# A change to a kernel

A Trainium2 kernel in raw Bass for eight cores. Each change is traced through the code before it is run; then its result is given, and at the end why.

## The inputs

From the reference program:

~~~python
D_MODEL = 1024
BATCH = 8
SEQ = 2048
DEPTH = 1
DEC_BATCH = 128
DEC_SEQ = 1
MIX_WIDTH = 2 * D_MODEL
CONV_CH = MIX_WIDTH // 2
CONV_GROUPS = 16
SHORT_CONV_W = 3
SSM_CH = MIX_WIDTH - CONV_CH
SSM_HEAD_DIM = 64
SSM_HEADS = SSM_CH // SSM_HEAD_DIM
SSM_GROUPS = 2
SSM_STATE = 128
SSM_CONV_W = 4
SSM_CHUNK = 128
XBC_CH = SSM_CH + 2 * SSM_GROUPS * SSM_STATE
IN_COLS = 3 * CONV_CH + SSM_CH + XBC_CH + SSM_HEADS
D_FF = 4 * D_MODEL
ALPHA = (2 * DEPTH) ** 0.25
BETA = (8 * DEPTH) ** -0.25
LN_EPS = 1e-5
RMS_EPS = 1e-5
def setup_inputs(seed: int = 0) -> dict:
    key = jax.random.key(seed)
    ks = jax.random.split(key, 32)
    f32 = jnp.float32
    nrm = lambda k, shape, s: jax.random.normal(k, shape, f32) * s
    dt0 = jnp.exp(jax.random.uniform(ks[20], (DEPTH, SSM_HEADS), f32, np.log(1e-3), np.log(1e-1)))
    return {
        'x_prompt': nrm(ks[0], (BATCH, SEQ, D_MODEL), 1.0),
        'x_sample': nrm(ks[1], (DEC_BATCH, DEC_SEQ, D_MODEL), 1.0),
        'state_conv': nrm(ks[2], (DEPTH, DEC_BATCH, SHORT_CONV_W - 1, CONV_CH), 1.0),
        'state_ssm_conv': nrm(ks[3], (DEPTH, DEC_BATCH, SSM_CONV_W - 1, XBC_CH), 1.0),
        'state_ssm': nrm(ks[4], (DEPTH, DEC_BATCH, SSM_HEADS, SSM_HEAD_DIM, SSM_STATE), 0.1),
        'c_prompt': nrm(ks[5], (BATCH, D_MODEL), 1.0),
        'c_sample': nrm(ks[6], (DEC_BATCH, D_MODEL), 1.0),
        'w_ada': nrm(ks[7], (DEPTH, D_MODEL, 6 * D_MODEL), 0.1 * D_MODEL ** -0.5),
        'b_ada': nrm(ks[8], (DEPTH, 6 * D_MODEL), 0.01),
        'w_in': nrm(ks[9], (DEPTH, D_MODEL, IN_COLS), D_MODEL ** -0.5),
        'conv_w': nrm(ks[10], (DEPTH, SHORT_CONV_W, CONV_CH), SHORT_CONV_W ** -0.5),
        'conv_norm_w': 1.0 + nrm(ks[11], (DEPTH, CONV_CH), 0.02),
        'ssm_conv_w': nrm(ks[12], (DEPTH, SSM_CONV_W, XBC_CH), SSM_CONV_W ** -0.5),
        'ssm_conv_b': nrm(ks[13], (DEPTH, XBC_CH), 0.01),
        'dt_bias': dt0 + jnp.log(-jnp.expm1(-dt0)),
        'a_log': jnp.log(jax.random.uniform(ks[14], (DEPTH, SSM_HEADS), f32, 1.0, 16.0)),
        'd_skip': 1.0 + nrm(ks[15], (DEPTH, SSM_HEADS), 0.02),
        'ssm_norm_w': 1.0 + nrm(ks[16], (DEPTH, SSM_CH), 0.02),
        'w_out': nrm(ks[17], (DEPTH, MIX_WIDTH, D_MODEL), BETA * MIX_WIDTH ** -0.5),
        'ln1_g': 1.0 + nrm(ks[18], (DEPTH, D_MODEL), 0.02),
        'ln1_b': nrm(ks[19], (DEPTH, D_MODEL), 0.01),
        'w_up': nrm(ks[21], (DEPTH, D_MODEL, D_FF), D_MODEL ** -0.5),
        'w_down': nrm(ks[22], (DEPTH, D_FF, D_MODEL), BETA * D_FF ** -0.5),
        'ln2_g': 1.0 + nrm(ks[23], (DEPTH, D_MODEL), 0.02),
        'ln2_b': nrm(ks[24], (DEPTH, D_MODEL), 0.01),
    }
~~~

## The kernel

This version passes the check below. Parts that the changes do not touch are left out, as marked.

~~~python
import numpy as np
from contextlib import ExitStack
import concourse.bass as bass
import concourse.mybir as mybir
from concourse.bass_utils import run_bass_kernel_spmd
F32 = mybir.dt.float32
BF16 = mybir.dt.bfloat16
AF = mybir.ActivationFunctionType
ALU = mybir.AluOpType
AX = mybir.AxisListType
T = 2048
NS = 16
NTOK = T + NS
ALPHA = 2.0 ** 0.25
LN_EPS = 1e-5 / (ALPHA * ALPHA)
RMS_EPS = 1e-5
NSLOT = 5
# ... lines 18 to 20 left out
V_BADA, V_CW, V_CNW, V_SCW, V_SCB = 0, 48, 72, 80, 128
V_L1G, V_L1B, V_L2G, V_L2B = 140, 148, 156, 164
V_DCH, V_ALCH, V_DTBCH, V_SNWCH = 172, 180, 188, 196
# ... lines 24 to 28 left out
def bc(ap, shape):
    return ap.broadcast_to(shape)
def mm(pe, out, pairs):
    last = None
    for i, (l, m) in enumerate(pairs):
        last = pe.matmul(out, lhsT=l, rhs=m, start=(i == 0), stop=(i == len(pairs) - 1))
    return last
def heads(ap):
    return ap.rearrange("p (h x) -> p h x", x=64)
def build_program():
    nc = bass.Bass("TRN2", target_bir_lowering=False)
    din = lambda n, sh: nc.dram_tensor(n, sh, F32, kind="ExternalInput").ap()
    dout = lambda n, sh: nc.dram_tensor(n, sh, F32, kind="ExternalOutput").ap()
    xT_d = din("xT", [4, 128, 4096])
    xsT_d = din("xsT", [128, 8 * NS])
    cT_d = din("cT", [128, 8 * 17])
# ... lines 45 to 50 stand in the diff
    cst_d = din("consts", [128, NC_])
    yT_d = dout("yT", [4, 128, 4096])
    ysT_d = dout("ysT", [128, 8 * NS])
# ... lines 54 to 56 left out
    ncs_d = dout("ncs", [128, 8 * NS * 2])
    nscs_d = dout("nscs", [128, 12 * NS * 3])
    nss_d = dout("nss", [NS, 128, 1024])
    bc_d = nc.dram_tensor("bc_rows", [NS, 512], F32, kind="Internal").ap()
    with ExitStack() as es:
        sem = lambda n: es.enter_context(nc.semaphore(n))
        sb = lambda n, sh, dt=F32: es.enter_context(nc.sbuf_tensor("s_" + n, sh, dt))
# ... lines 64 to 67 left out
        vecs = sb("vecs", [128, NV])
        cst = sb("cst", [128, NC_])
        mod = sb("mod", [128, 48, 17])
        cTf = sb("cTf", [128, 8, 17])
        cTb = sb("cTb", [128, 8, 17], BF16)
# ... lines 73 to 76 left out
        DI = sb("DI", [128, 8, 128], BF16)
# ... lines 78 to 82 left out
        wdt = sb("wdt", [128, 8, 16], BF16)
        A2 = sb("A2", [128, 8])
        B2 = sb("B2", [128, 8])
# ... lines 86 to 88 left out
        stsc = sb("stsc", [128, 12, NS, 3])
# ... lines 90 to 93 left out
        small = sb("small", [128, 64])
        psum = es.enter_context(nc.psum_tensor("pb", [128, 4096], F32))
        psumb = psum.bitcast(BF16)
        pb = [psum[:, i * 512:(i + 1) * 512] for i in range(8)]
# ... lines 98 to 103 left out
        r2f = lambda off, n: R2[:, off:off + n]
        r2b = lambda off, n: R2b[:, 2 * off:2 * off + n]
# ... lines 106 to 108 left out
        ones = cst[:, C_ONES:C_ONES + 128]
        blocks = []
        def addblk(d):
# ... lines 112 to 118 stand in the diff
                B_XBC.append(addblk(D_XBC + n))
            for _ in range(3 if n < 6 else 1):
                B_ADA.append(addblk(D_ADA + len(B_ADA)))
        B_Z = [addblk(D_Z + c) for c in range(4)]
        B_CONV = [[addblk(D_CONV + 3 * kb + g) for g in range(3)] for kb in range(4)]
        B_OUT = {}
        for cb, h in ((1, 1), (2, 0), (2, 1), (3, 0), (3, 1)):
            B_OUT[cb, h] = addblk(D_OUT + 2 * cb + h)
        B_UP, B_DN = [], []
        for q in range(4):
# ... lines 129 to 138 stand in the diff
        d_out = sem("d_out")
        d_wo = [sem(f"d_wo{i}") for i in range(3)]
        d_x = [sem(f"d_x{i}") for i in range(7)]
        c_act, c_dve = sem("c_act"), sem("c_dve")
        mm_ada, modv, u_act, u_dve, us_ok = sem("mm_ada"), sem("modv"), sem("u_act"), sem("u_dve"), sem("us_ok")
        mm_x, mm_xs, ac0, a_tail, tap, halo, silu, xsc, cs_ok, xcs_ok, l_ns, mm_dt, dts_ok = (
            sem(n) for n in ("mm_x", "mm_xs", "ac0", "a_tail", "tap", "halo", "silu", "xsc", "cs_ok", "xcs_ok", "l_ns", "mm_dt", "dts_ok"))
        p_dt, sp_dve, sp_act, p_cum, ac_act, ac_dve, v_a3, p_a3, a_a3 = (
            sem(n) for n in ("p_dt", "sp_dve", "sp_act", "p_cum", "ac_act", "ac_dve", "v_a3", "p_a3", "a_a3"))
        p_xT, p_bT, p_cb, p_row, p_seg, p_y, p_st, p_z, p_ss = (sem(n) for n in ("p_xT", "p_bT", "p_cb", "p_row", "p_seg", "p_y", "p_st", "p_z", "p_ss"))
        a_xt, a_btok, a_E, a_L, a_sbf, a_th, a_sq, a_rs = (sem(n) for n in ("a_xt", "a_btok", "a_E", "a_L", "a_sbf", "a_th", "a_sq", "a_rs"))
        v_xd, v_m, v_sadd, v_z, v_gate, v_fin, v_s0 = (sem(n) for n in ("v_xd", "v_m", "v_sadd", "v_z", "v_gate", "v_fin", "v_s0"))
        l_xw, l_ce, l_dec = sem("l_xw"), sem("l_ce"), sem("l_dec")
        sm_dve, sm_act, p_sT, a_bx, l_sd, v_st, p_zs, zs_ok, p_sn = (sem(n) for n in ("sm_dve", "sm_act", "p_sT", "a_bx", "l_sd", "v_st", "p_zs", "zs_ok", "p_sn"))
        p_g, p_h, p_b, p_q, a_gcs, a_cB, a_sqc, a_rsc, v_pf, v_cA, v_gb, v_ymc, v_cz, l_ncp, l_ncs = (
            sem(n) for n in ("p_g", "p_h", "p_b", "p_q", "a_gcs", "a_cB", "a_sqc", "a_rsc", "v_pf", "v_cA", "v_gb", "v_ymc", "v_cz", "l_ncp", "l_ncs"))
        mm_o, v_xs, v_dns = (sem(n) for n in ("mm_o", "v_xs", "v_dns"))
        LN = [dict((n, sem(f"{n}{j}")) for n in ("v_x", "a_lsq", "p_mean", "p_msq", "v_stat", "a_rstd", "v_ln", "l_ln", "a_ln", "v_sv")) for j in range(2)]
# ... lines 157 to 166 stand in the diff
        late_ada = lambda c: pb[7][:, 320 + (c - 16 - 6 * grp_of(c)) * 17:337 + (c - 16 - 6 * grp_of(c)) * 17]
        xdt = [R1[:, i * 1024:(i + 1) * 1024] for i in range(2)]
        xTb = R1[:, 2048:3072]
# ... lines 170 to 177 left out
        zs = [r2f(4096 + i * 2048, 2048).rearrange("p (k t) -> p k t", t=256) for i in range(2)]
        sel = r2b(8192, 2048)[0:48, :].rearrange("p (h s) -> p h s", s=128)
        nsel = r2b(9216, 2048)[0:48, :].rearrange("p (h s) -> p h s", s=128)
        Mh = [r2b(10240 + i * 1024, 2048).rearrange("p (h s) -> p h s", s=128) for i in range(2)]
        CE = [r2b(12288 + i * 1024, 2048).rearrange("p (h s) -> p h s", s=128) for i in range(2)]
        Sst, Sbf = r2f(14336, 1024), r2b(15360, 1024)
# ... lines 184 to 206 left out
        Xt.append(R2[:, 16384:16512].rearrange("p (k t) -> p k t", t=NS))
        X1 = lambda kd, t0, n: Xt[t0 // 512][:, kd, t0 % 512:t0 % 512 + n]
        wo3 = [r2b(13312 + i * 1024, 2048).rearrange("p (k c) -> p k c", c=256) for i in range(3)]
# ... lines 210 to 217 left out
        ysTr = ysT_d.rearrange("p (k t) -> p k t", t=NS)
        iters = [(kb, cc, i) for kb in range(4) for cc in range(2) for i in range(5)]
        NI = len(iters)
        sample_at = lambda s: 2 * (s // 5) + (s % 5) // 2 if s < NI and s % 5 in (1, 3) else None
# ... lines 222 to 228 stand in the diff
        for n, b in enumerate(B_Z):
            used_up[b] = (p_zs, 1)
        for kb in range(4):
# ... lines 232 to 249 left out
        h_ready = [[q * 40 + 1 + max(g for g, (f, t) in enumerate(up_order(q)) if t == i) for i in range(5)] for q in range(4)]
        wout = lambda cb, h, kk, cc: (wo3[2 * cb + h] if 2 * cb + h < 3 else wslot(B_OUT[cb, h]))[:, kk, cc * 128:(cc + 1) * 128]
        loaded = lambda b: (d_w[b % NSLOT], 16 * (b // NSLOT + 1))
        wslot = lambda b: ring[b % NSLOT]
        col = lambda b, kk, cc: wslot(b)[:, kk, cc * 128:(cc + 1) * 128]
        def load_blocks(pool, b0, b1):
            for b in range(b0, b1):
                if b >= NSLOT:
                    pool.wait_ge(*used_up[b - NSLOT])
                pool.dma_start(out=wslot(b)[:, :, :], in_=blocks[b]).then_inc(d_w[b % NSLOT], 16)
        def pe_program(pe):
            def modulation(blk0, blk1):
                for c in range(2 * blk0, 2 * blk1):
# ... lines 263 to 274 stand in the diff
                if cc == 0 and h == 0:
                    pe.wait_ge(*loaded(b))
                if n >= 3:
                    pe.wait_ge(tap, 3 * (n - 2))
                    pe.wait_ge(a_tail, n - 2)
                for i in (2 * h, 2 * h + 1):
                    if kx == 0:
                        pe.wait_ge(u_act, 4 * (i + 1))
# ... lines 283 to 290 stand in the diff
                    mm(pe, pb[7][:, kx * 16:(kx + 1) * 16], [(col(b, kk, cc), Uv[:, kk, T:NTOK]) for kk in range(8)]).then_inc(mm_xs, 1)
                if n == 4:
                    pe.wait_ge(d_wdt, 16)
# ... lines 294 to 309 stand in the diff
                    for c in range(8):
                        last = pe.transpose(out=pbb[6][0:48, c * 128:(c + 1) * 128], in_=A3[:, q * 8 + c, :], identity=identb[:])
                    last.then_inc(p_a3, 1)
# ... lines 313 to 327 stand in the diff
                for j in range(4):
                    last = pe.matmul(pb[2][:, j * 128:(j + 1) * 128], lhsT=sel[:, 4 * q + j, :], rhs=acs3[:, c * 128:(c + 1) * 128], start=True, stop=True)
                last.then_inc(p_row, 1)
            def segs(c, q):
# ... lines 332 to 335 left out
                for j in range(4):
                    last = pe.matmul(pb[3][:, j * 128:(j + 1) * 128], lhsT=sel[:, 4 * q + j, :], rhs=acs3[:, c * 128:(c + 1) * 128], start=False, stop=(j == 3))
                last.then_inc(p_seg, 1)
            def gate_proj(c, u):
# ... lines 340 to 345 left out
                pe.wait_ge(*loaded(B_Z[ku]))
                for cc in range(2):
                    last = mm(pe, pb[7][:, cc * 256:(cc + 1) * 256], [(col(B_Z[ku], kk, cc), Uv[:, kk, (c // 2) * 256:(c // 2 + 1) * 256]) for kk in range(8)])
                last.then_inc(p_z, 1)
            def state(m, g):
# ... lines 351 to 353 left out
                mm(pe, pb[6][:, :], [(Btok[m % 2][:, g * 128:(g + 1) * 128], xdtw[m % 2][:, g * 512:(g + 1) * 512])]).then_inc(p_st, 1)
            def out_heads(m, g):
# ... lines 356 to 360 left out
                for kx in range(4 * g, 4 * g + 4):
                    cs = slice((kx % 4) * 128, (kx % 4 + 1) * 128)
                    pe.matmul(pb[4 + g][:, cs], lhsT=DI[:, kx, :], rhs=ymix[:, 8 + kx, m * 128:(m + 1) * 128], start=True, stop=False)
                    for h2 in range(2):
                        h = 2 * kx + h2
                        hs, ps = slice(h * 64, (h + 1) * 64), slice(h2 * 64, (h2 + 1) * 64)
                        pe.matmul(pb[4 + g][ps, cs], lhsT=xdt[m % 2][:, hs], rhs=Mh[m % 2][:, h, :], start=False, stop=False)
                        last = pe.matmul(pb[4 + g][ps, cs], lhsT=Sbf[:, hs], rhs=CE[m % 2][:, h, :], start=False, stop=True)
                last.then_inc(p_y, 1)
            for c in range(18):
                m = c - 1
                if c < 16:
# ... lines 373 to 375 left out
                    for kx in range(8):
                        last = pe.transpose(out=pbb[0][:, kx * 128:(kx + 1) * 128], in_=ymix[:, 8 + kx, ts_], identity=identb[:])
                    last.then_inc(p_xT, 1)
                    if c >= 1:
                        pe.wait_ge(v_m, 4 * c)
# ... lines 381 to 386 stand in the diff
                        last = pe.matmul(pb[1][:, g * 128:(g + 1) * 128], lhsT=BCT[:, g, ts_], rhs=BCT[:, 2 + g, ts_], start=True, stop=True)
                    last.then_inc(p_cb, 1)
# ... lines 389 to 397 left out
                if c >= 3 and c % 2 == 1:
# ... lines 399 to 402 left out
                    for g in range(2):
                        last = mm(pe, pb[7][:, g * 256:(g + 1) * 256], [(onesb[:], sqp[:, 4 * g + kk, :]) for kk in range(4)])
                    last.then_inc(p_ss, 1)
# ... lines 406 to 409 left out
                if c == 16:
                    pe.wait_ge(v_z, 32)
                    for k in range(8):
                        last = mm(pe, pb[7][:, k * 16:(k + 1) * 16], [(col(B_Z[k // 2], kk, k % 2), Uv[:, kk, T:NTOK]) for kk in range(8)])
                    last.then_inc(p_zs, 1)
# ... lines 415 to 422 left out
            for k in range(4):
                last = pe.transpose(out=pb[0][0:16, k * 128:(k + 1) * 128], in_=xcs[:, 8 + k, :], identity=ident)
            last.then_inc(p_sT, 1)
            pe.wait_ge(sm_act, 5)
            pe.wait_ge(v_fin, 64)
            for s in range(NI + 2):
                if s < NI:
                    kb, cc, i = iters[s]
# ... lines 431 to 440 left out
                if 0 <= s - 1 < NI:
                    kb, cc, i = iters[s - 1]
# ... lines 443 to 464 left out
            for p, (t0, n) in enumerate(ORDER1):
                for kd in range(8):
                    cb, cc = divmod(kd, 2)
# ... lines 468 to 475 left out
                    if p == 0 and kd == 3:
                        pe.wait_ge(sm_act, 7)
                        for gr in range(2):
                            last = mm(pe, pb[7][:, gr * 16:(gr + 1) * 16], [(onesb[:], sqs[:, 4 * gr + kk, :]) for kk in range(4)])
# ... lines 480 to 486 left out
            for q in range(4):
                for j, (f, t) in enumerate(up_order(q)):
                    b, cc = B_UP[q][f // 2], f % 2
                    t0, n = TILES[t]
                    g = q * 40 + j
                    if cc == 0 and t == 0:
                        pe.wait_ge(*loaded(b))
# ... lines 494 to 503 left out
                    mm(pe, bank_up(q, j)[:, 0:n], [(col(b, kk, cc), Vv[:, kk, t0:t0 + n]) for kk in range(8)]).then_inc(mm_up, 1)
                    if q == 0 and j == 1:
                        ln_stats(LN[0], 4, ORDER1)
                for j, (kd, t0, n) in enumerate(dn_order(q)):
                    b, cc = B_DN[q][kd // 2], kd % 2
                    g = q * 40 + j
                    if cc == 0 and j in (kd * 5, kd):
                        pe.wait_ge(*loaded(b))
# ... lines 512 to 514 left out
                    mm(pe, bank_dn(q, j)[:, 0:n], [(col(b, kk, cc), HQ[:, kk, t0:t0 + n]) for kk in range(8)]).then_inc(mm_dn, 1)
# ... lines 516 to 518 left out
        def act_program(act):
            A = lambda out, in_, func=AF.Copy, **kw: act.activation(out=out, in_=in_, func=func, **kw)
            act.wait_ge(d_cT, 16)
            A(cTb[:], cTf[:]).then_inc(c_act, 1)
# ... lines 523 to 529 left out
            act.wait_ge(modv, 2)
            for i in range(4):
                act.wait_ge(d_xin[i], 16)
                for kk in range(0, 8, 2):
                    A(Uv[:, kk, i * 512:(i + 1) * 512], xin[i][:, kk, :], AF.Identity, scale=mod[:, 8 + kk, 0:1], bias=mod[:, kk, 0:1]).then_inc(u_act, 1)
            def silu_of(n):
# ... lines 536 to 542 stand in the diff
                act.wait_ge(mm_x, n + 1)
                if n >= 3:
# ... lines 545 to 551 stand in the diff
                if n == 8:
                    act.wait_ge(sp_dve, 1)
                    A(spt[1], spt[0], AF.Abs).then_inc(sp_act, 1)
                    act.wait_ge(sp_act, 1)
# ... lines 556 to 578 stand in the diff
                Q = 4 * c + q
                act.wait_ge(p_row, Q + 1)
                if Q >= 2:
# ... lines 582 to 655 left out
            def sample_bx(j):
# ... lines 657 to 660 left out
                for k in range(8):
                    last = A(T1s[:, k * 128:(k + 1) * 128], BCb[j % 2][:, (k // 4) * 128:(k // 4 + 1) * 128], AF.Copy, scale=xdts[:, k, j:j + 1])
                last.then_inc(a_bx, 1)
            act.wait_ge(v_cz, 2)
            for s in range(NI + 2):
                if s < NI:
                    kb, cc, i = iters[s]
# ... lines 668 to 756 left out
        def dve_program(dve):
            def tt(out, in0, in1, op):
                return dve.tensor_tensor(out=out, in0=in0, in1=in1, op=op)
            def ts(out, in0, s1, s2=None, op0=ALU.mult, op1=None):
                if op1 is None:
                    return dve.tensor_scalar(out=out, in0=in0, scalar1=s1, scalar2=None, op0=op0)
                return dve.tensor_scalar(out=out, in0=in0, scalar1=s1, scalar2=s2, op0=op0, op1=op1)
            def stt(out, in0, s, in1, op0=ALU.mult, op1=ALU.add):
                return dve.scalar_tensor_tensor(out=out, in0=in0, scalar=s, in1=in1, op0=op0, op1=op1)
            dve.wait_ge(d_cst, 16)
            dve.wait_ge(d_vecs, 16)
            for kx in range(8):
                last = ts(DI[:, kx, :], ident, vecs[:, V_DCH + kx:V_DCH + kx + 1])
            last.then_inc(c_dve, 1)
            ts(maskb[:], bc(cst[:, C_MGT:C_MGT + 128].unsqueeze(1), [128, 4, 128]), MASKED).then_inc(c_dve, 1)
            dve.wait_ge(c_act, 6)
            ts(aneg[:], aneg[:], -1.0).then_inc(c_dve, 1)
            ts(anegch[:], anegch[:], -1.0).then_inc(c_dve, 1)
# ... lines 775 to 791 stand in the diff
                src = (pb[7][:, 320:320 + (c1 - c0) * 17].rearrange("p (c x) -> p c x", x=17) if grp
                       else pb[5][:, :].rearrange("p (c x) -> p c x", x=32)[:, :, 0:17])
                tt(mod[:, c0:c1, :], src, bc(vecs[:, V_BADA + c0:V_BADA + c1].unsqueeze(2), [128, c1 - c0, 17]), ALU.add).then_inc(modv, 1)
            mod_bias(0)
            dve.wait_ge(modv, 1)
            ts(mod[:, 8:16, :], mod[:, 8:16, :], 1.0, op0=ALU.add).then_inc(modv, 1)
            dve.wait_ge(modv, 2)
            for i in range(4):
                dve.wait_ge(d_xin[i], 16)
                for kk in range(1, 8, 2):
                    ts(Uv[:, kk, i * 512:(i + 1) * 512], xin[i][:, kk, :], mod[:, 8 + kk, 0:1], mod[:, kk, 0:1], ALU.mult, ALU.add).then_inc(u_dve, 1)
                if i == 0:
                    dve.wait_ge(d_xs, 16)
# ... lines 805 to 826 stand in the diff
                    dve.tensor_copy(out=dtr, in_=pb[6][0:16, 256:272]).then_inc(dts_ok, 1)
                if n == 9:
                    dve.wait_ge(sp_act, 3)
                    ts(spt[0], spt[0], 0.0, op0=ALU.max).then_inc(sp_dve, 1)
                    dve.wait_ge(sp_dve, 2)
                    tt(dtall, spt[0], spt[1], ALU.add).then_inc(sp_dve, 1)
# ... lines 833 to 839 stand in the diff
                    dve.tensor_copy(out=A3[:, :, 0:16], in_=d3(acs)).then_inc(v_a3, 1)
                    dve.wait_ge(v_a3, 1)
                    tt(r1, d3(acs), A3[:, :, 0:16], ALU.subtract).then_inc(v_a3, 1)
                    dve.wait_ge(v_a3, 2)
                    dve.tensor_copy(out=A3[:, :, 16:32], in_=r1).then_inc(v_a3, 1)
                    dve.wait_ge(v_a3, 3)
# ... lines 846 to 868 stand in the diff
                for kx in range(kx0, kx0 + 4):
                    stt(ymix[:, 8 + kx, P * 256:(P + 1) * 256], zs[P % 2][:, kx, :], vecs[:, V_SNWCH + kx:V_SNWCH + kx + 1], rstdp[:, kx // 4, :],
                        ALU.mult, ALU.mult).then_inc(v_fin, 1)
            def gate_silu(c, u):
# ... lines 873 to 877 left out
                stt(zs[(c // 2) % 2][:, 2 * ku:2 * ku + 2, :], th, 1.0, pb[7][:, :].rearrange("p (k t) -> p k t", t=256), ALU.add, ALU.mult).then_inc(v_z, 1)
            def weigh(c, q):
# ... lines 880 to 883 left out
                tt(Mh[c % 2][:, 4 * q:4 * q + 4, :], Lq[q % 2], bc(pb[1][:, (q // 2) * 128:(q // 2 + 1) * 128].unsqueeze(1), [128, 4, 128]), ALU.mult).then_inc(v_m, 1)
            def add_state(m, g):
# ... lines 886 to 888 left out
                tt(half, pb[6][:, :], half, ALU.add).then_inc(v_sadd, 1)
# ... lines 890 to 894 left out
            for c in range(20):
# ... lines 896 to 898 left out
                if c < 16:
# ... lines 900 to 902 left out
                    tt(heads(xdt[c % 2]), heads(pbb[0][:, 0:1024]), bc(dtall[:, c * 16:(c + 1) * 16].unsqueeze(2), [128, 16, 64]), ALU.mult).then_inc(v_xd, 1)
# ... lines 904 to 911 left out
                    weigh(c, 2)
                    weigh(c, 3)
# ... lines 914 to 919 stand in the diff
            dve.wait_ge(p_y, 32)
            dve.wait_ge(p_seg, 64)
            dve.wait_ge(l_xw, 16)
            tt(t13, dts[:], bc(vecs[:, V_DTBCH:V_DTBCH + 8].unsqueeze(2), [128, 8, NS]), ALU.add).then_inc(sm_dve, 1)
            dve.wait_ge(sm_act, 3)
            ts(t1s, t1s, 0.0, op0=ALU.max).then_inc(sm_dve, 1)
            dve.wait_ge(sm_dve, 2)
            tt(k2(dtch), t1s, t2s, ALU.add).then_inc(sm_dve, 1)
            dve.wait_ge(sm_dve, 3)
            tt(dAch, dtch, bc(anegch[:, :].unsqueeze(2), [128, 8, NS]), ALU.mult).then_inc(sm_dve, 1)
            tt(xdts, xcs[:, 0:8, :], dtch, ALU.mult).then_inc(sm_dve, 1)
            def sample_state(j):
# ... lines 932 to 934 left out
                tt(Sj, Sj, T1s, ALU.add).then_inc(v_st, 1)
                dve.wait_ge(v_st, 3 * j + 1)
                tt(T1s.rearrange("p (g k n) -> p g k n", g=2, k=4), Sj.rearrange("p (g k n) -> p g k n", g=2, k=4), bc(C.unsqueeze(2), [128, 2, 4, 128]), ALU.mult).then_inc(v_st, 1)
                dve.wait_ge(v_st, 3 * j + 2)
                dve.tensor_reduce(out=ysm[:, :, j], in_=T1s.rearrange("p (k n) -> p k n", n=128), axis=AX.X, op=ALU.add).then_inc(v_st, 1)
# ... lines 940 to 942 left out
            for s in range(NI + 2):
                if s < NI:
                    kb, cc, i = iters[s]
# ... lines 946 to 1068 left out
            tt(Vv[:, :, T:NTOK], dts[:], mod[:, 24:32, 1:17], ALU.add).then_inc(L["v_sv"], 8)
            for q in range(4):
# ... lines 1071 to 1082 left out
                for j, (kd, t0, n) in enumerate(dn_order(q)):
# ... lines 1084 to 1086 left out
                    if n > NS:
                        stt(X, bank_dn(q, j)[:, 0:n], mod[:, 40 + kd, 0:1], X).then_inc(v_res, 1)
                    else:
                        if g >= 40:
                            dve.wait_ge(v_res, (q - 1) * 40 + 5 * kd + 5)
                        tt(dts[:, kd, :], bank_dn(q, j)[:, 0:n], mod[:, 40 + kd, 1:17], ALU.mult).then_inc(v_dns, 1)
                        dve.wait_ge(v_dns, q * 8 + kd + 1)
                        tt(X, X, dts[:, kd, :], ALU.add).then_inc(v_res, 1)
# ... lines 1095 to 1107 left out
            ln_moments(LN[1], 5, ORDER2)
            ln_shift(LN[1], 5, ORDER2)
            dve.wait_ge(LN[1]["v_stat"], 24)
# ... lines 1111 to 1120 stand in the diff
            pool.wait_ge(u_act, 12)
# ... lines 1122 to 1128 stand in the diff
            for c in range(17):
                m = c - 1
                if c >= 1:
                    if m >= 1:
                        pool.wait_ge(a_sbf, 2 * m)
                    pool.tensor_tensor(out=heads(Sst), in0=heads(Sst), in1=bc(dec[:, m * 16:(m + 1) * 16].unsqueeze(2), [128, 16, 64]), op=ALU.mult).then_inc(l_dec, 1)
                if c < 16:
# ... lines 1136 to 1138 left out
                    pool.tensor_tensor(out=heads(xdtw[c % 2]), in0=heads(xTb), in1=bc(wst[:, c * 16:(c + 1) * 16].unsqueeze(2), [128, 16, 64]), op=ALU.mult).then_inc(l_xw, 1)
                    for q in range(4):
# ... lines 1141 to 1143 left out
                        pool.tensor_tensor(out=CE[c % 2][:, 4 * q:4 * q + 4, :], in0=Eq[q % 2],
                                           in1=bc(BCT[:, 2 + q // 2, c * 128:(c + 1) * 128].unsqueeze(1), [128, 4, 128]), op=ALU.mult).then_inc(l_ce, 1)
# ... lines 1146 to 1152 left out
            for kb in range(4):
                for cc in range(2):
                    k = kb * 2 + cc
                    for j in (2 * k, 2 * k + 1):
                        pool.wait_ge(d_st[j % 2], 16 * (j // 2 + 1))
                        pool.tensor_tensor(out=Stb[j % 2], in0=Stb[j % 2], in1=bc(dAch[:, :, j].unsqueeze(2), [128, 8, 128]), op=ALU.mult).then_inc(l_sd, 1)
# ... lines 1159 to 1165 left out
            def ln_adds(L, p, order):
                n = order[p][1]
                pool.wait_ge(L["v_stat"], 4 * p + 4)
                for kk in range(8):
                    xn = lt1[(8 * p + kk) % 4][:, 0:n]
                    pool.wait_ge(L["v_ln"], 8 * p + kk + 1)
                    pool.tensor_tensor(out=xn, in0=xn, in1=lnmr[p % 2][:, 0:n], op=ALU.add).then_inc(L["l_ln"], 1)
            for p in range(4):
                ln_adds(LN[0], p, ORDER1)
            load_blocks(pool, B_UP[0][0], B_DN[0][0] + 1)
            ln_adds(LN[0], 4, ORDER1)
            load_blocks(pool, B_DN[0][1], len(blocks))
            for p in range(6):
                ln_adds(LN[1], p, ORDER2)
        def sp_program(sp):
            tile_kt = lambda d, i: d[i].rearrange("p (k t) -> p k t", t=512)
            sp.dma_start(out=cTf[:], in_=cT_d.rearrange("p (k j) -> p k j", j=17)).then_inc(d_cT, 16)
# ... lines 1183 to 1192 stand in the diff
            sp.wait_ge(l_ns, 1)
            sp.dma_start(out=nscp_d, in_=nscp_sb[:].rearrange("p a b -> p (a b)")).then_inc(d_out, 16)
            sp.dma_start(out=nscs_d, in_=nscs_sb[:].rearrange("p a b c -> p (a b c)")).then_inc(d_out, 16)
# ... lines 1196 to 1203 left out
            sp.wait_ge(cs_ok, 8)
# ... lines 1205 to 1223 left out
            for i in range(3):
                sp.dma_start(out=Xt[i], in_=tile_kt(xT_d, i)).then_inc(d_x[i], 16)
            for i in range(4):
                if i > 0:
                    sp.wait_ge(mm_o, 34 if i < 3 else 36)
                sp.dma_start(out=Xt[3][:, 2 * i:2 * i + 2, :], in_=tile_kt(xT_d, 3)[:, 2 * i:2 * i + 2, :]).then_inc(d_x[3 + i], 16)
# ... lines 1230 to 1251 left out
def kernel(x_prompt, x_sample, state_conv, state_ssm_conv, state_ssm, c_prompt, c_sample,
# ... lines 1253 to 1261 left out
    vecs = np.zeros((128, NV), np.float32)
    vecs[:, V_BADA:V_BADA + 48] = _fm(b_ada, 48)
    for tap in range(3):
        vecs[:, V_CW + tap * 8:V_CW + tap * 8 + 8] = _fm(conv_w[tap], 8)
    vecs[:, V_CNW:V_CNW + 8] = _fm(conv_norm_w, 8)
    for tap in range(4):
# ... lines 1268 to 1280 left out
    consts = np.zeros((128, NC_), np.float32)
    idx = np.arange(128)
    consts[:, C_ID:C_ID + 128] = np.eye(128, dtype=np.float32)
# ... lines 1284 to 1287 left out
    consts[0:48, C_SEL:C_SEL + 16] = np.tile(np.eye(16, dtype=np.float32), (3, 1))
# ... lines 1289 to 1291 left out
    seq += [in_b[g * 4 + kb][None] for kb in range(4) for g in (1, 2, 0)]
    seq += [out_b[h][cb][None] for cb in range(4) for h in range(2)]
# ... lines 1294 to 1299 stand in the diff
    in_maps = []
    for b in range(8):
        js = slice(16 * b, 16 * b + 16)
        stc = state_conv[0, js]
        stsc = state_ssm_conv[0, js]
        in_maps.append({
            "xT": tiles(x_prompt[b].T),
            "xsT": runs(x_sample[js, 0, :].T),
            "cT": runs(np.concatenate([c_prompt[b:b + 1], c_sample[js]], axis=0).T),
# ... lines 1309 to 1315 stand in the diff
        _CACHE["nc"] = build_program()
    res = run_bass_kernel_spmd(_CACHE["nc"], in_maps, core_ids=list(range(8)))
    R = res.results
    y_prompt = np.stack([R[b]["yT"].reshape(4, 128, 8, 512).transpose(0, 3, 2, 1).reshape(2048, 1024) for b in range(8)]).astype(np.float32)
    y_sample = np.concatenate([R[b]["ysT"].reshape(128, 8, 16).transpose(2, 1, 0).reshape(16, 1024) for b in range(8)], axis=0)[:, None, :].astype(np.float32)
    ncp = np.stack([R[b]["ncp"].reshape(128, 8, 2).transpose(2, 1, 0).reshape(2, 1024) for b in range(8)])[None]
    nscp = np.stack([R[b]["nscp"].reshape(128, 12, 3).transpose(2, 1, 0).reshape(3, 1536) for b in range(8)])[None]
    nsp = np.stack([R[b]["nsp"].reshape(128, 16, 64).transpose(1, 2, 0) for b in range(8)])[None]
    ncs = np.concatenate([R[b]["ncs"].reshape(128, 8, 16, 2).transpose(2, 3, 1, 0).reshape(16, 2, 1024) for b in range(8)], axis=0)[None]
    nscs = np.concatenate([R[b]["nscs"].reshape(128, 12, 16, 3).transpose(2, 3, 1, 0).reshape(16, 3, 1536) for b in range(8)], axis=0)[None]
    nss = np.concatenate([R[b]["nss"].reshape(16, 128, 8, 128).transpose(0, 2, 1, 3).reshape(16, 16, 64, 128) for b in range(8)], axis=0)[None]
    c = lambda a: np.ascontiguousarray(a, dtype=np.float32)
    return (c(y_prompt), c(y_sample), c(ncp), c(nscp), c(nsp), c(ncs), c(nscs), c(nss))
~~~

## The check

Each version is built for the chip and then run in the instruction-level simulator with its race detector on. The run must end, and the outputs must be finite and agree with the reference within bounds. A version can fail by a data race, a semaphore race, a deadlock, NaN or inf, wrong values, a read of memory that it has not written, or a refusal by the build. The simulator fills memory that was never written with NaN and refuses most reads of bytes that still belong to an earlier tile.

## Change 1, to the kernel above

~~~diff
--- before.py
+++ after.py
@@ -45,6 +45,7 @@
     stc_d = din("stc", [128, 8 * NS * 2])
     stsc_d = din("stsc", [128, 12 * NS * 3])
     sts_d = din("sts", [NS, 128, 1024])
+    wada_d = din("wada", [4, 128, 4096])
     wblk_d = din("wblk", [86, 128, 2048])
     wdt_d = din("wdt", [128, 128])
     vecs_d = din("vecs", [128, NV])
@@ -112,7 +113,7 @@
             blocks.append(wblk_d[d].rearrange("p (k c) -> p k c", c=256))
             return len(blocks) - 1
         D_ADA, D_XBC, D_Z, D_CONV, D_OUT, D_MLP = 0, 24, 30, 34, 46, 54
-        B_ADA = [addblk(D_ADA + c) for c in range(8)]
+        B_ADA = [None] * 8
         B_XBC = [addblk(D_XBC)]
         for n in range(1, 7):
             if n < 6:
@@ -129,10 +130,11 @@
             B_UP.append([addblk(D_MLP + 8 * q + i) for i in range(4)])
             B_DN.append([addblk(D_MLP + 8 * q + 4 + i) for i in range(4)])
         SEQ = [(kx, h) for h in range(2) for kx in range(4)] + [(kx, h) for kx in range(4, 12) for h in range(2)]
-        LATE = [1 if n >= 5 and n % 4 else 0 for n in range(24)]
+        LATE = [1 if n >= 5 and n % 4 else 0 for n in range(21)] + [2, 2, 0]
         d_vecs, d_cst, d_cT, d_xs, d_stc, d_stsc, d_wdt = (sem("d_" + n) for n in ("vecs", "cst", "cT", "xs", "stc", "stsc", "wdt"))
         d_w = [sem(f"d_w{i}") for i in range(NSLOT)]
         d_xin = [sem(f"d_xin{i}") for i in range(4)]
+        d_ada = [sem(f"d_ada{i}") for i in range(4)]
         d_st = [sem(f"d_st{i}") for i in range(2)]
         d_bc = [sem(f"d_bc{i}") for i in range(3)]
         d_nss = [sem(f"d_nss{i}") for i in range(2)]
@@ -157,10 +159,12 @@
         mm_up, a_rl, v_h, mm_dn, v_res = sem("mm_up"), sem("a_rl"), sem("v_h"), sem("mm_dn"), sem("v_res")
         xin = [x.rearrange("p (k t) -> p k t", t=512) for x in (R1f[:, 0:4096], R1f[:, 4096:8192], r2f(12320, 4096), R1f[:, 12352:16448])]
         ustmp = xcs[:, 0:8, :]
+        ada0 = r2b(0, 16384).rearrange("p (b k c) -> p b k c", k=8, c=256)
         BCT = r2b(0, 4 * T).rearrange("p (k t) -> p k t", t=T)
         xps = [psum[:, i * 1024:(i + 1) * 1024] for i in range(3)]
         xac = [r2f(4096 + i * 1024, 1024) for i in range(3)]
-        cs1, cs2 = (r2f(7680 + i * 192, 192).rearrange("p (k j) -> p k j", j=NS) for i in range(2))
+        cs1, cs2 = (r2f(11300 + i * 192, 192).rearrange("p (k j) -> p k j", j=NS) for i in range(2))
+        seam = lambda kx, d: small[:, 16 + (kx % 2) * 12 + d * 3:16 + (kx % 2) * 12 + d * 3 + d]
         E16 = r2f(10240, 1024)[0:16, :].rearrange("p (h x) -> p h x", x=64)
         dtr = r2f(11264, 16)[0:16, :]
         grp_of = lambda c: min((c - 16) // 6, 4)
@@ -222,7 +226,7 @@
         taps_before = [sum(2 if i < 4 else 3 for (_, _, i) in iters[:s]) for s in range(NI + 1)]
         full_before = [sum(1 for (_, _, i) in iters[:s] if i < 4) for s in range(NI + 1)]
         used_up = {}
-        for n, b in enumerate(B_ADA):
+        for n, b in list(enumerate(B_ADA))[8:]:
             used_up[b] = (mm_ada, n + 1)
         for n, b in enumerate(B_XBC):
             used_up[b] = (mm_xs, 2 * (n + 1))
@@ -263,12 +267,17 @@
                     b, cc = B_ADA[c // 2], c % 2
                     if cc == 0:
                         pe.wait_ge(*loaded(b))
-                    out = pb[5][:, c * 32:c * 32 + 17] if c < 16 else late_ada(c)
-                    last = mm(pe, out, [(col(b, kk, cc), cTb[:, kk, :]) for kk in range(8)])
+                    last = mm(pe, late_ada(c), [(col(b, kk, cc), cTb[:, kk, :]) for kk in range(8)])
                     if cc == 1:
                         last.then_inc(mm_ada, 1)
             pe.wait_ge(c_act, 1)
-            modulation(0, 8)
+            for n in range(8):
+                if n % 2 == 0:
+                    pe.wait_ge(d_ada[n // 2], 16)
+                for cc in range(2):
+                    c = 2 * n + cc
+                    last = mm(pe, pb[5][:, c * 32:c * 32 + 17], [(ada0[:, n, kk, cc * 128:(cc + 1) * 128], cTb[:, kk, :]) for kk in range(8)])
+                last.then_inc(mm_ada, 1)
             late = 8
             for n, (kx, h) in enumerate(SEQ):
                 b, cc = B_XBC[kx // 2], kx % 2
@@ -283,8 +292,8 @@
                         pe.wait_ge(u_dve, 4 * (i + 1))
                     last = mm(pe, xps[n % 3][:, (i % 2) * 512:(i % 2 + 1) * 512], [(col(b, kk, cc), Uv[:, kk, i * 512:(i + 1) * 512]) for kk in range(8)])
                 last.then_inc(mm_x, 1)
-                if n >= 8 and n % 4 == 1:
-                    pe.wait_ge(modv, 2 + n // 4 - 1)
+                if n >= 8 and n % 4 == 1 or n == 23:
+                    pe.wait_ge(modv, 1 + n // 4 if n < 23 else 7)
                 if h == 1:
                     if kx == 0:
                         pe.wait_ge(us_ok, 2)
@@ -294,16 +303,17 @@
                     for c in range(16):
                         mm(pe, pb[6][:, c * 16:(c + 1) * 16], [(Uv[:, kk, c * 128:(c + 1) * 128], wdt[:, kk, :]) for kk in range(8)])
                     mm(pe, pb[6][0:16, 256:272], [(wdt[:, kk, :], Uv[:, kk, T:NTOK]) for kk in range(8)]).then_inc(p_dt, 1)
-                if n == 10:
+                if n == 12:
                     pe.wait_ge(ac_dve, 1)
                     pe.wait_ge(dts_ok, 1)
                     mm(pe, pb[6][:, 0:256], [(mle, dta)]).then_inc(p_cum, 1)
                     mm(pe, pb[6][:, 256:512], [(ones, dta)]).then_inc(p_cum, 1)
+                if n == 13:
                     for k in range(8):
                         last = pe.matmul(pb[7][:, 192 + k * 16:208 + k * 16], lhsT=E16[:, 2 * k:2 * k + 2, :], rhs=dtr, start=True, stop=True)
                     last.then_inc(mm_dt, 1)
-                if n in (16, 18):
-                    q = (n - 16) // 2
+                if n in (19, 21):
+                    q = (n - 19) // 2
                     pe.wait_ge(v_a3, 5)
                     if q == 1:
                         pe.wait_ge(a_a3, 1)
@@ -313,15 +323,10 @@
                 if LATE[n]:
                     modulation(late, late + LATE[n])
                     late += LATE[n]
-            modulation(late, 24)
             pe.wait_ge(ac_dve, 3)
-            pe.wait_ge(silu, 24)
-            pe.wait_ge(a_tail, 24)
+            pe.wait_ge(silu, 23)
+            pe.wait_ge(a_tail, 23)
             pe.wait_ge(v_s0, 4)
-            pe.wait_ge(modv, 7)
-            pe.wait_ge(a_a3, 2)
-            pe.wait_ge(dts_ok, 2)
-            pe.wait_ge(xsc, 1)
             def rows(c, q):
                 if 4 * c + q >= 1:
                     pe.wait_ge(a_E, 4 * c + q)
@@ -381,6 +386,13 @@
                     for g in range(2):
                         last = pe.transpose(out=pbb[1][:, 512 + g * 128:512 + (g + 1) * 128], in_=BCT[:, g, ts_], identity=identb[:])
                     last.then_inc(p_bT, 1)
+                    if c == 0:
+                        pe.wait_ge(modv, 7)
+                        pe.wait_ge(dts_ok, 2)
+                        pe.wait_ge(xsc, 1)
+                        pe.wait_ge(a_a3, 2)
+                    if c == 7:
+                        pe.wait_ge(silu, 24)
                     gate_proj(c, 0)
                     pe.wait_ge(a_btok, c + 1)
                     for g in range(2):
@@ -536,7 +548,7 @@
                 kx, h = SEQ[n]
                 act.wait_ge(tap, 3 * n + 3)
                 if h == 1:
-                    act.wait_ge(halo, 3 * kx + 3)
+                    act.wait_ge(halo, 6 * kx + 6)
                 out = ymix[:, 8 + kx, h * 1024:(h + 1) * 1024] if kx < 8 else BCT[:, kx - 8, h * 1024:(h + 1) * 1024]
                 A(out, xac[n % 3], AF.Silu, bias=vecs[:, V_SCB + kx:V_SCB + kx + 1]).then_inc(silu, 1)
             for n, (kx, h) in enumerate(SEQ):
@@ -545,7 +557,7 @@
                     act.wait_ge(silu, n - 2)
                 A(xac[n % 3], xps[n % 3], AF.Copy, scale=vecs[:, V_SCW + 36 + kx:V_SCW + 37 + kx]).then_inc(ac0, 1)
                 if h == 0 and kx >= 4:
-                    act.wait_ge(halo, 3 * (kx - 3))
+                    act.wait_ge(halo, 6 * (kx - 3))
                 A(small[:, (kx % 4) * 4:(kx % 4) * 4 + 3] if h == 0 else nscp_sb[:, kx, :], xps[n % 3][:, 1021:1024]).then_inc(a_tail, 1)
                 if n >= 1:
                     silu_of(n - 1)
@@ -556,23 +568,23 @@
                     A(spt[1], spt[1], AF.Exp, scale=-1.0).then_inc(sp_act, 1)
                     act.wait_ge(sp_act, 2)
                     A(spt[1], spt[1], AF.Ln, bias=1.0).then_inc(sp_act, 1)
-                if n == 12:
+                if n == 14:
                     act.wait_ge(p_cum, 2)
                     A(acs, pb[6][:, 0:256]).then_inc(ac_act, 1)
                     A(dec, pb[6][:, 256:512], AF.Exp).then_inc(ac_act, 1)
-                if n == 15:
+                if n == 17:
                     act.wait_ge(ac_dve, 2)
                     A(wst, wst, AF.Exp, scale=-1.0).then_inc(ac_act, 1)
-                if n in (18, 20):
-                    q = (n - 18) // 2
+                if n in (21, 23):
+                    q = (n - 21) // 2
                     act.wait_ge(p_a3, q + 1)
                     A(acs3[:, q * 1024:(q + 1) * 1024], pbb[6][0:48, 0:1024]).then_inc(a_a3, 1)
-            silu_of(23)
             act.wait_ge(mm_xs, 12)
             act.wait_ge(modv, 7)
             A(nscs_sb[:, :, :, 2], pb[7][:, 0:192].rearrange("p (k j) -> p k j", j=NS)).then_inc(xsc, 1)
             act.wait_ge(mm_dt, 1)
             A(dts[:].rearrange("p a b -> p (a b)"), pb[7][:, 192:320]).then_inc(dts_ok, 1)
+            silu_of(23)
             act.wait_ge(cs_ok, 8)
             A(xcs[:], cs1, AF.Silu).then_inc(xcs_ok, 1)
             def exp_rows(c, q):
@@ -775,17 +787,6 @@
             for out, sign in ((sel, 1.0), (nsel, -1.0)):
                 ts(out, bc(cst[0:48, C_SEL:C_SEL + 16].unsqueeze(2), [48, 16, 128]), sign).then_inc(v_s0, 1)
             ts(E16, bc(cst[0:16, C_ID:C_ID + 16].unsqueeze(2), [16, 16, 64]), 1.0).then_inc(c_dve, 1)
-            wb = lambda k: bc(vecs[:, V_SCW + k * 12:V_SCW + k * 12 + 12].unsqueeze(2), [128, 12, NS])
-            dve.wait_ge(d_stsc, 16)
-            tt(cs1, stsc[:, :, :, 0], wb(0), ALU.mult).then_inc(cs_ok, 1)
-            for k in (1, 2):
-                if k == 2:
-                    dve.wait_ge(cs_ok, 3)
-                tt(cs2, stsc[:, :, :, k], wb(k), ALU.mult).then_inc(cs_ok, 1)
-                dve.wait_ge(cs_ok, 2 * k)
-                tt(cs1, cs1, cs2, ALU.add).then_inc(cs_ok, 1)
-            dve.wait_ge(cs_ok, 5)
-            tt(cs1, cs1, bc(vecs[:, V_SCB:V_SCB + 12].unsqueeze(2), [128, 12, NS]), ALU.add).then_inc(cs_ok, 1)
             def mod_bias(grp):
                 dve.wait_ge(mm_ada, (8, 11, 14, 17, 20, 24)[grp])
                 c0, c1 = (0, 16, 22, 28, 34, 40, 48)[grp:grp + 2]
@@ -805,22 +806,28 @@
                     tt(ustmp, xs[:], mod[:, 8:16, 1:17], ALU.mult).then_inc(us_ok, 1)
                     dve.wait_ge(us_ok, 1)
                     tt(Uv[:, :, T:NTOK], ustmp, mod[:, 0:8, 1:17], ALU.add).then_inc(us_ok, 1)
+            wb = lambda k: bc(vecs[:, V_SCW + k * 12:V_SCW + k * 12 + 12].unsqueeze(2), [128, 12, NS])
+            dve.wait_ge(d_stsc, 16)
+            tt(cs1, stsc[:, :, :, 0], wb(0), ALU.mult).then_inc(cs_ok, 1)
+            for k in (1, 2):
+                if k == 2:
+                    dve.wait_ge(cs_ok, 3)
+                tt(cs2, stsc[:, :, :, k], wb(k), ALU.mult).then_inc(cs_ok, 1)
+                dve.wait_ge(cs_ok, 2 * k)
+                tt(cs1, cs1, cs2, ALU.add).then_inc(cs_ok, 1)
+            dve.wait_ge(cs_ok, 5)
+            tt(cs1, cs1, bc(vecs[:, V_SCB:V_SCB + 12].unsqueeze(2), [128, 12, NS]), ALU.add).then_inc(cs_ok, 1)
             d3 = lambda ap: ap.rearrange("p (c h) -> p c h", h=16)
             for n, (kx, h) in enumerate(SEQ):
                 w = lambda k: vecs[:, V_SCW + k * 12 + kx:V_SCW + k * 12 + kx + 1]
                 ac, ps = xac[n % 3], xps[n % 3]
-                if n >= 8 and n % 4 == 0:
-                    mod_bias(n // 4 - 1)
+                if n in (8, 12, 16, 20, 23):
+                    mod_bias(n // 4 - 1 if n < 23 else 5)
                 dve.wait_ge(a_tail, n + 1)
                 for d in (1, 2, 3):
                     if d > 1:
                         dve.wait_ge(tap, 3 * n + d - 1)
                     stt(ac[:, d:1024], ps[:, 0:1024 - d], w(3 - d), ac[:, d:1024]).then_inc(tap, 1)
-                if h == 1:
-                    tail = small[:, (kx % 4) * 4:(kx % 4) * 4 + 3]
-                    for d in (1, 2, 3):
-                        dve.wait_ge(*(tap, 3 * n + 3) if d == 1 else (halo, 3 * kx + d - 1))
-                        stt(ac[:, 0:d], tail[:, 3 - d:3], w(3 - d), ac[:, 0:d]).then_inc(halo, 1)
                 if n == 6:
                     dve.wait_ge(p_dt, 1)
                     tt(d3(spt[0]), d3(pb[6][:, 0:256]), bc(vecs[:, V_DTB:V_DTB + 16].unsqueeze(1), [128, 16, 16]), ALU.add).then_inc(sp_dve, 1)
@@ -833,7 +840,7 @@
                     dve.wait_ge(sp_dve, 3)
                     dve.wait_ge(c_dve, 5)
                     tt(d3(dta), d3(dtall), bc(aneg[:, :].unsqueeze(1), [128, 16, 16]), ALU.mult).then_inc(ac_dve, 1)
-                if n == 13:
+                if n == 15:
                     dve.wait_ge(ac_act, 2)
                     tt(wst, acs, pb[6][:, 256:512], ALU.subtract).then_inc(ac_dve, 1)
                     r1, r2 = d3(spt[0]), d3(spt[1])
@@ -846,23 +853,13 @@
                     tt(r2, r1, A3[:, :, 16:32], ALU.subtract).then_inc(v_a3, 1)
                     dve.wait_ge(v_a3, 4)
                     dve.tensor_copy(out=A3[:, :, 32:48], in_=r2).then_inc(v_a3, 1)
-                if n == 16:
+                if n == 18:
                     dve.wait_ge(ac_act, 3)
                     tt(wst, wst, dtall, ALU.mult).then_inc(ac_dve, 1)
-            mod_bias(5)
             dve.wait_ge(xsc, 1)
             tt(cs2, nscs_sb[:, :, :, 2], wb(3), ALU.mult).then_inc(cs_ok, 1)
             dve.wait_ge(cs_ok, 7)
             tt(cs1, cs1, cs2, ALU.add).then_inc(cs_ok, 1)
-            dve.wait_ge(modv, 7)
-            ts(mod[:, 32:40, :], mod[:, 32:40, :], 1.0, op0=ALU.add).then_inc(modv, 1)
-            ts(mod[:, 16:24, :], mod[:, 16:24, :], 1.0, 1.0 / ALPHA, op0=ALU.add, op1=ALU.mult).then_inc(modv, 1)
-            ts(mod[:, 40:48, :], mod[:, 40:48, :], 1.0, 1.0 / ALPHA, op0=ALU.add, op1=ALU.mult).then_inc(modv, 1)
-            dve.wait_ge(modv, 10)
-            tt(A2[:], vecs[:, V_L1G:V_L1G + 8], mod[:, 32:40, 0], ALU.mult).then_inc(modv, 1)
-            tt(B2[:], vecs[:, V_L1B:V_L1B + 8], mod[:, 32:40, 0], ALU.mult).then_inc(modv, 1)
-            dve.wait_ge(modv, 12)
-            tt(B2[:], B2[:], mod[:, 24:32, 0], ALU.add).then_inc(modv, 1)
             dve.wait_ge(ac_dve, 3)
             def finish(P, kx0):
                 dve.wait_ge(a_rs, 2 * P + 2)
@@ -914,6 +911,15 @@
                 if 1 <= c <= 16:
                     add_state(m, 1)
                     gate(m, 1)
+            dve.wait_ge(modv, 7)
+            ts(mod[:, 32:40, :], mod[:, 32:40, :], 1.0, op0=ALU.add).then_inc(modv, 1)
+            ts(mod[:, 16:24, :], mod[:, 16:24, :], 1.0, 1.0 / ALPHA, op0=ALU.add, op1=ALU.mult).then_inc(modv, 1)
+            ts(mod[:, 40:48, :], mod[:, 40:48, :], 1.0, 1.0 / ALPHA, op0=ALU.add, op1=ALU.mult).then_inc(modv, 1)
+            dve.wait_ge(modv, 10)
+            tt(A2[:], vecs[:, V_L1G:V_L1G + 8], mod[:, 32:40, 0], ALU.mult).then_inc(modv, 1)
+            tt(B2[:], vecs[:, V_L1B:V_L1B + 8], mod[:, 32:40, 0], ALU.mult).then_inc(modv, 1)
+            dve.wait_ge(modv, 12)
+            tt(B2[:], B2[:], mod[:, 24:32, 0], ALU.add).then_inc(modv, 1)
             k2 = lambda ap: ap.rearrange("p k j -> p (k j)")
             t13, t23 = (x.rearrange("p (k j) -> p k j", j=NS) for x in (t1s, t2s))
             dve.wait_ge(v_fin, 64)
@@ -1111,10 +1117,14 @@
             for kk in range(8):
                 ln_scale(LN[1], 5, kk, ORDER2, freed2)
         def pool_program(pool):
-            load_blocks(pool, 0, 5)
+            for i in range(4):
+                pool.dma_start(out=r2b(2048 * i, 4096), in_=wada_d[i]).then_inc(d_ada[i], 16)
             pool.dma_start(out=wdt[:], in_=wdt_d.rearrange("p (k c) -> p k c", c=16)).then_inc(d_wdt, 16)
-            load_blocks(pool, 5, B_XBC[1] + 1)
-            pool.wait_ge(d_xin[2], 16)
+            pool.wait_ge(mm_ada, 8)
+            load_blocks(pool, B_XBC[0], B_XBC[0] + 1)
+            pool.wait_ge(d_xin[1], 16)
+            load_blocks(pool, B_XBC[1], B_XBC[1] + 1)
+            pool.wait_ge(d_xin[3], 16)
             load_blocks(pool, B_XBC[1] + 1, B_XBC[2])
             pool.wait_ge(d_stsc, 16)
             pool.tensor_copy(out=nscs_sb[:, :, :, 0:2], in_=stsc[:, :, :, 1:3]).then_inc(l_ns, 1)
@@ -1122,7 +1132,24 @@
             pool.wait_ge(u_dve, 12)
             pool.memset(Sst, 0.0).then_inc(v_s0, 1)
             pool.memset(Sbf, 0.0).then_inc(v_s0, 1)
-            load_blocks(pool, B_XBC[2], B_Z[3] + 1)
+            nxt = B_XBC[2]
+            for n, (kx, h) in enumerate(SEQ):
+                if h == 1:
+                    ac, tail = xac[n % 3], small[:, (kx % 4) * 4:(kx % 4) * 4 + 3]
+                    pool.wait_ge(a_tail, n + 1)
+                    for d in (1, 2, 3):
+                        if kx >= 2:
+                            pool.wait_ge(halo, 6 * (kx - 1))
+                        pool.tensor_scalar(out=seam(kx, d), in0=tail[:, 3 - d:3], scalar1=vecs[:, V_SCW + (3 - d) * 12 + kx:V_SCW + (3 - d) * 12 + kx + 1],
+                                           scalar2=None, op0=ALU.mult).then_inc(halo, 1)
+                    pool.wait_ge(tap, 3 * n + 3)
+                    for d in (1, 2, 3):
+                        pool.wait_ge(halo, 6 * kx + 2 + d)
+                        pool.tensor_tensor(out=ac[:, 0:d], in0=seam(kx, d), in1=ac[:, 0:d], op=ALU.add).then_inc(halo, 1)
+                if n in (4, 6, 10, 14, 18, 22):
+                    load_blocks(pool, nxt, nxt + (1 if n == 4 else 4))
+                    nxt += 1 if n == 4 else 4
+            assert nxt == B_Z[3] + 1
             nxt = B_Z[3] + 1
             pool.wait_ge(v_s0, 4)
             pool.wait_ge(ac_dve, 3)
@@ -1183,10 +1210,10 @@
             sp.dma_start(out=vecs[:], in_=vecs_d).then_inc(d_vecs, 16)
             sp.dma_start(out=cst[:], in_=cst_d).then_inc(d_cst, 16)
             sp.dma_start(out=xs[:], in_=xsT_d.rearrange("p (k j) -> p k j", j=NS)).then_inc(d_xs, 16)
+            sp.wait_ge(d_ada[2], 16)
+            for i in range(4):
+                sp.dma_start(out=xin[i], in_=tile_kt(xT_d, i)).then_inc(d_xin[i], 16)
             sp.dma_start(out=stsc[:].rearrange("p a b c -> p (a b c)"), in_=stsc_d).then_inc(d_stsc, 16)
-            for i in range(4):
-                sp.wait_ge(*loaded(B_ADA[(3, 5, 6, 7)[i]]))
-                sp.dma_start(out=xin[i], in_=tile_kt(xT_d, i)).then_inc(d_xin[i], 16)
             sp.dma_start(out=stc[:].rearrange("p a b c -> p (a b c)"), in_=stc_d).then_inc(d_stc, 16)
             sp.wait_ge(a_tail, 24)
             sp.wait_ge(xsc, 1)
@@ -1294,6 +1321,7 @@
     for q in range(4):
         seq += [up_b[q * 4:q * 4 + 4], dn_b[q]]
     wblk = np.ascontiguousarray(np.concatenate(seq, axis=0))
+    wada = np.ascontiguousarray(wblk[0:8].reshape(4, 2, 128, 2048).transpose(0, 2, 1, 3).reshape(4, 128, 4096))
     wdt = np.ascontiguousarray(w_in[:, 5632:5648].reshape(8, 128, 16).transpose(1, 0, 2).reshape(128, 128))
     tiles = lambda xT: np.ascontiguousarray(xT.reshape(8, 128, 4, 512).transpose(2, 1, 0, 3).reshape(4, 128, 4096))
     runs = lambda xT: np.ascontiguousarray(xT.reshape(8, 128, -1).transpose(1, 0, 2).reshape(128, -1))
@@ -1309,7 +1337,7 @@
             "stc": np.ascontiguousarray(stc.reshape(16, 2, 8, 128).transpose(3, 2, 0, 1).reshape(128, -1)),
             "stsc": np.ascontiguousarray(stsc.reshape(16, 3, 12, 128).transpose(3, 2, 0, 1).reshape(128, -1)),
             "sts": np.ascontiguousarray(state_ssm[0, js].reshape(16, 8, 128, 128).transpose(0, 2, 1, 3).reshape(16, 128, 1024)),
-            "wblk": wblk, "wdt": wdt,
+            "wada": wada, "wblk": wblk, "wdt": wdt,
             "vecs": vecs, "consts": consts,
         })
     if "nc" not in _CACHE:
~~~

### Trace

1. Hunks in order.
- `wada_d` `[4,128,4096]` is a new input.
- `B_ADA = [None] * 8`: the first eight modulation blocks leave the ring, so ring indices shift.
- `LATE`: 12 single blocks, then 2 at n=21, 2 at n=22 and 0 at n=23. New `d_ada[4]`.
- `ada0` overlays R2; `cs1`/`cs2` move from 7680 to 11300; `seam` uses `small`.
- `used_up` skips the first eight.
- PE: early modulation reads `ada0`; new modv wait at n=23; p_cum moves to n=12, mm_dt to 13, A3 transposes to 19/21; end waits fall to 23 and others move to c=0 and c=7.
- ACT: halo counts double; acs/dec, wst and acs3 move to n=14, 17, 21/23; `silu_of(23)` moves down.
- DVE: the cs block moves after U; halo work leaves; mod_bias(5) goes to n=23; wst steps go to 15/18; modv 8–13 move after the chunk loop.
- Pool: loads the ada pieces, does the halo work, interleaves the block loads.
- SP: load order. Host: `wada`.

2. ada layout. `r2b(2048 * i, 4096)` is bf16 columns 4096i to 4096i+4095, which are blocks 2i and 2i+1 of `"p (b k c)"` (2048 each). The host transpose `(0, 2, 1, 3)` of `wblk[0:8]` puts blocks 2i and 2i+1 side by side per partition. The layouts match, and 8·8·256 = 16384. The fp32 to bf16 cast is issued from Pool; the Trainium skill's DMA page ties casts to that queue.

3. ada0 occupies fp32 columns 0–8191 of R2. Who else writes there early? BCT (0–4095) is written from silu 16 on; xac (4096–7167) from ACT n=0 after `mm_x` 1. PE issues those matmuls after all of ada0's, and TensorE matmuls complete in program order. sel starts at 8192, E16 at 10240, xin[2] at 12320. The old cs1 at 7680 would have collided; it now takes 11300–11683, above dtr (11264–11279) and below xin[2]. It lies inside Mh[1], first written at chunk 1. ACT reads cs1 into xcs before any exp_rows, and DVE's own last use is before its chunk loop. The waits inside weigh are left out, but Mh is formed from Lq, an ACT product of the exp phase.

4. Ring indices. XBC0=0, XBC1=1, ADA8–10=2–4, XBC2=5, ADA11–13=6–8, XBC3=9, ADA14–16=10–12, XBC4=13, ADA17–19=14–16, XBC5=17, ADA20–22=18–20, ADA23=21, Z=22–25. Pool loads 0, 1, 2–4, then 5 at n=4 and four each at 6, 10, 14, 18, 22: 5+1+20 = 26 = `B_Z[3] + 1`. The assert holds.

5. Can Pool, now both loader and halo worker, deadlock?
- n=4: block 5 needs mm_xs 2 (PE n=5); PE n=5 needs tap 9, a_tail 3.
- n=6: blocks 6–9 need mm_xs 4 and mm_ada 9, 10, 11, all by PE n=7. PE n=7 needs tap 15, a_tail 5 and block 4. ACT reaches n=4 without a halo.
- n=10: needs mm_xs 6 and mm_ada 14 (PE n=11); PE n=11 needs tap 27, a_tail 9. ACT n=8 needs silu 6, hence the halo of Pool n=5, already issued.
- n=14: needs mm_xs 8, mm_ada 17 (PE n=15), which needs tap 39, a_tail 13; ACT n=12 needs silu 10, hence halo of n=9.
- n=18: needs mm_xs 10, mm_ada 20 (PE n=19), which needs tap 51 and v_a3 5 from DVE n=15; that needs p_cum from PE n=12.
- n=22: needs mm_xs 12 (PE n=23), which waits modv 7. DVE n=23 starts with mod_bias(5), waiting mm_ada 24 from PE n=22, whose blocks 20 and 21 came in the n=18 batch.
No cycle.

6. PE n=21 waits `a_a3` 1, which ACT gives at its n=21 after mm_x 22. PE increments mm_x to 22 before that wait. ACT first does silu_of(20), tap 63; DVE n=20 needs mm_ada 20 from PE n=19. It closes.

7. LATE totals 12+4 = 16, so late ends at 24. The mod_bias needs 11, 14, 17, 20, 24 are met by PE n=7, 11, 15, 19, 22. modv waits are 3, 4, 5, 6 at n=9, 13, 17, 21, and 7 at n=23.

8. Bank 7 collisions? Between each group's last modulation and the next modv wait PE runs only an h=0 step, with no mm_xs and no modulation. mm_dt, now at n=13, sits after the modv 4 wait. At n=23 mm_xs waits modv 7. ACT reads bank 7 after mm_xs 12 and modv 7, and the first gate_proj waits dts_ok 2 and xsc 1. The bank is never shared in time.

9. Bank 6: p_cum waits ac_dve 1 and dts_ok 1; ACT n=14 and DVE n=15 read it; PE n=19 waits v_a3 5, which follows DVE's bank read on the same strict FIFO queue and is itself behind ac_act 2. The second transpose waits a_a3 1, and c=0 waits a_a3 2 before later use. rows, which reads acs3, is called in lines left out after the printed c=0 waits; no call appears in the printed lines before them.

10. PE leaves the loop at silu 23. Could step 23's taps still read banks 4 and 5? Yes; but PE starts with banks 0 and 1, whose tap and tail readers (n=21) precede silu 22. Banks 2 and 3 held n=22, whose taps precede silu 23. Banks 4 and 5 are written by out_heads after c≥1 waits `v_m` 4, which DVE reaches only after its n=23 taps. ACT's a_tail 24 read precedes silu_of(22) on its queue.

11. silu 24 writes BCT[:, 3, 1024:], first read by PE at c=8; c=7 waits silu 24. Pool reads it for CE from Eq, which ACT makes after silu_of(23). xac[2], read by silu_of(23), shares columns with zs[1], first written at c=2 from th, another ACT product after that silu. zs[0] covers xac[0] and xac[1], free at silu 23.

12. Halo arithmetic. `seam(kx, d)` takes columns 19, 22–23, 25–27 and 31, 34–35, 37–39 of `small`, clear of tails 0–15. Any other use of those columns lies in lines left out. Pool multiplies `tail[:, 3-d:3]` by w(3-d), as the removed stt did. The counts are three products (6kx+1..3), then adds waiting 6kx+3, +4, +5; silu waits 6kx+6. Only Pool increments halo. Seam reuse waits 6(kx-1), meaning kx-2 finished; tail reuse waits 6(kx-3), meaning kx-4 finished. The adds wait tap 3n+3. All operands are SBUF, legal for Pool. Its vecs read has no direct d_vecs wait, but DVE waited it, then modv 2 to ACT, then a_tail to Pool.

13. modv 8–13 now come after the chunk loop. Printed waits on modv before that are at most 7; scaled `mod`, A2 and B2 are used by later phases. The early cs block waits d_stsc, which SP now issues after xin, and SP waits only d_ada[2]. Sst's memset still waits u_act 12 and u_dve 12, past xin[2].

14. Forecast: no fault was found. The riskiest access is PE's chunk phase starting while step 23 is still being read; `pe.wait_ge(v_m, 4 * c)` and the c=7 silu wait close it. What remains is unseen lines, mainly other uses of `small` or of R2 near 11300.

Verdict before the run: it passes the check (chance of passing: 86 in 100).

### Result

The version passed the check. It also gave the right result on a Trainium2 chip.

## Why change 1 passed

A near version failed with a data race:

~~~text
PsumBankConflict: PSUM bank conflict (core 0): DVE READ(pb) and the earlier PE WRITE(pb) both use PSUM bank 7, partitions 0-31, and nothing orders them: the earlier instruction is PE instruction #626 and engine DVE is only synchronized with PE instructions through #600.
Prior Instruction I-719 :  PE Matmult out=[dt.float32@pb_set+3888:[[4096, 128], [1, 16]]] in=[dt.float32@s_R2_set+11264:[[16512, 16], [1, 16]], dt.float32@s_R2_set+11136:[[16512, 16], [1, 128]]] start_tensor_calc=True stop_tensor_calc=True tile_size=(32, 128) tile_position=(0, 0)  update:S[mm_dt]++1
[cut]
~~~

From that version to this one:

~~~diff
--- before.py
+++ after.py
@@ -293,6 +293,6 @@
                     last = mm(pe, xps[n % 3][:, (i % 2) * 512:(i % 2 + 1) * 512], [(col(b, kk, cc), Uv[:, kk, i * 512:(i + 1) * 512]) for kk in range(8)])
                 last.then_inc(mm_x, 1)
-                if n >= 8 and n % 4 == 1:
-                    pe.wait_ge(modv, 2 + n // 4 - 1)
+                if n >= 8 and n % 4 == 1 or n == 23:
+                    pe.wait_ge(modv, 1 + n // 4 if n < 23 else 7)
                 if h == 1:
                     if kx == 0:
@@ -309,4 +309,5 @@
                     mm(pe, pb[6][:, 0:256], [(mle, dta)]).then_inc(p_cum, 1)
                     mm(pe, pb[6][:, 256:512], [(ones, dta)]).then_inc(p_cum, 1)
+                if n == 13:
                     for k in range(8):
                         last = pe.matmul(pb[7][:, 192 + k * 16:208 + k * 16], lhsT=E16[:, 2 * k:2 * k + 2, :], rhs=dtr, start=True, stop=True)
~~~

The weak place is PSUM bank 7, which takes late modulation results, `mm_xs` results and the `mm_dt` product, while DVE reads it in `mod_bias`. The rule, from the message and the Trainium skill's PSUM page: two engines may not touch one bank and partition quadrant unordered, even at disjoint columns.

The near version issued the `mm_dt` matmuls at n=12, beside `p_cum`. DVE's `mod_bias(2)` runs at its own n=12 and waits only `mm_ada` 14, which PE gives at n=11. Nothing ordered the two. The message names the write: 3888 = 7·512 + 304, and 304 is `192 + k * 16` at k=7, with `mm_dt` updated. The part shown does not print the DVE read, but its numbers pick out `mod_bias(2)`: from #600 to #626 are 26 instructions, the 16 `mm_x`, 2 `p_cum` and 8 `mm_dt` matmuls of n=12 that follow the one giving `mm_ada` 14.

Here `if n == 13:` places those matmuls after `pe.wait_ge(modv, 1 + n // 4 if n < 23 else 7)`, which is `modv` 4, given when `mod_bias(2)` ends. Before the change `mm_dt` stood at n=10, behind `modv` 3 and ahead of the `mm_ada` 14 that `mod_bias(2)` waits for.

The added `n == 23` wait orders the last `mm_xs` after `mod_bias(5)` in the same way; no run of a version lacking only that wait is shown.

The trace in hindsight. Step 8 decided it: it puts `mm_dt` "after the modv 4 wait"; the near version had that wait too, but issued `mm_dt` one step ahead of it.

One sentence there is false: "Between each group's last modulation and the next modv wait PE runs only an h=0 step". Each modv wait stands behind the `mm_x` matmuls of its own step, which is h=1 (n=9, 13, 17, 21 and 23), and after the last group, finished at n=22, PE runs no h=0 step at all, only those of step 23. These matmuls write banks 0 to 5 (4 and 5 at n=23), so the conclusion stands.

Step 14 ranks the chunk phase as riskiest; the near run failed in bank 7.

Steps 3, 9, 11, 12 and 14 rest partly on left-out lines: `weigh`, the calls of `rows`, `th`, the `Eq` lines, and other uses of `small` and R2. The pass settles those doubts for the simulator, and the right result on the chip is consistent with it.

To carry over. When a matmul into a PSUM bank that another engine reads is moved to a later step, check that the wait for that engine's latest read of the bank stands before the new place, even if the columns differ.
